# A change to a kernel

A Trainium2 kernel in raw Bass for eight cores. Each change is traced through the code before it is run; then its result is given, and at the end why.

## The inputs

From the reference program:

~~~python
D_MODEL = 1024
BATCH = 8
SEQ = 2048
DEPTH = 1
DEC_BATCH = 128
DEC_SEQ = 8
N_MEM = 256
D_A = 384
D_B = 384
N_XHEADS = 4
XHEAD_DIM = 64
D_X = N_XHEADS * XHEAD_DIM
D_MIX = D_A + D_B + D_X
CONV_A = 3
CONV_B = 31
SPLIT_SIZES = (D_A, D_A, D_A, D_A, D_B, D_B, D_B, D_X, D_X)
D_IN = 4 * D_A + 3 * D_B + 2 * D_X
EPS = 1e-6
def setup_inputs(seed: int = 0) -> dict:
    key = jax.random.key(seed)
    ks = jax.random.split(key, 24)
    f32 = jnp.float32
    nrm = lambda k, shape, s: jax.random.normal(k, shape, f32) * s
    return {
        "x_prompt": nrm(ks[0], (BATCH, SEQ, D_MODEL), 1.0),
        "x_sample": nrm(ks[1], (DEC_BATCH, DEC_SEQ, D_MODEL), 1.0),
        "state_conv_a": nrm(ks[2], (DEPTH, DEC_BATCH, CONV_A - 1, D_A), 1.0),
        "state_conv_b": nrm(ks[3], (DEPTH, DEC_BATCH, CONV_B - 1, D_B), 0.5),
        "cache_mem_k": nrm(ks[4], (DEPTH, DEC_BATCH, N_MEM, N_XHEADS, XHEAD_DIM), 1.0),
        "cache_mem_v": nrm(ks[5], (DEPTH, DEC_BATCH, N_MEM, N_XHEADS, XHEAD_DIM), 1.0),
        "mem_prompt": nrm(ks[6], (BATCH, N_MEM, D_MODEL), 1.0),
        "g_norm": 1.0 + nrm(ks[7], (DEPTH, D_MODEL), 0.02),
        "w_in": nrm(ks[8], (DEPTH, D_MODEL, D_IN), D_MODEL ** -0.5),
        "w_conv_a": nrm(ks[9], (DEPTH, CONV_A, D_A), CONV_A ** -0.5),
        "b_conv_a": nrm(ks[10], (DEPTH, D_A), 0.01),
        "w_conv_b": nrm(ks[11], (DEPTH, CONV_B, D_B), CONV_B ** -0.5),
        "b_conv_b": nrm(ks[12], (DEPTH, D_B), 0.01),
        "ln_g": 1.0 + nrm(ks[13], (DEPTH, D_B), 0.02),
        "ln_b": nrm(ks[14], (DEPTH, D_B), 0.01),
        "w_out": nrm(ks[15], (DEPTH, D_MIX, D_MODEL), D_MIX ** -0.5),
        "g_mem": 1.0 + nrm(ks[16], (DEPTH, D_MODEL), 0.02),
        "w_mem_k": nrm(ks[17], (DEPTH, D_MODEL, D_X), D_MODEL ** -0.5),
        "w_mem_v": nrm(ks[18], (DEPTH, D_MODEL, D_X), D_MODEL ** -0.5),
        "g_final": 1.0 + nrm(ks[19], (D_MODEL,), 0.02),
    }
~~~

## The kernel

This version passes the check below. Parts that the changes do not touch are left out, as marked.

~~~python
import numpy as np
import concourse.bass as bass
import concourse.mybir as mybir
from concourse.bass_utils import run_bass_kernel_spmd
from contextlib import ExitStack
F32 = mybir.dt.float32
BF16 = mybir.dt.bfloat16
AF = mybir.ActivationFunctionType
ALU = mybir.AluOpType
AXX = mybir.AxisListType.X
EPS = 1e-6
NCORES = 8
COL = {"bg": 0, "cg": 384, "v": 768, "za": 1152, "ab": 1536, "gb": 1920, "zb": 2304, "q": 2688, "zx": 2944}
CHUNKS = [(g, j) for j in range(3) for g in ("gb", "ab")] + [("q", 0), ("q", 1), ("zx", 0), ("zx", 1)]
CHUNKS += [("zb", j) for j in range(3)] + [(g, j) for j in range(3) for g in ("cg", "v", "za", "bg")]
CH = {c: i for i, c in enumerate(CHUNKS)}
MUL = {"ab": 0.5, "q": 0.125}
# ... lines 18 to 21 left out
PREP = [("p", 0, t) for t in range(4)] + [("s", 0, 0), ("m", 0, 0), ("m", 0, 1)]
PREP += [("p", b, t) for b in (1, 2, 3) for t in range(4)]
NP = {k: i for i, k in enumerate(PREP)}
S = "s"
OUT = [(b, t) for b in (0, 1, 2) for t in range(4)] + [(S, 0)] + [(3, t) for t in range(4)]
NO = {k: i for i, k in enumerate(OUT)}
NEXT = [PREP[7:11], PREP[11:15], PREP[15:19], []]
LAST_HALVES = (slice(0, 512), slice(512, 1024))
# ... lines 30 to 32 left out
S_BANKS = [("s_" + g, [(g, j) for j in range(3)]) for g in ("gb", "ab")] + [("s_qz", [("q", 0), ("q", 1), ("zx", 0), ("zx", 1)])]
S_BANKS += [("s_" + g, [(g, j) for j in range(3)]) for g in ("zb", "cg", "v", "za", "bg")]
ACT_S = ["tanh", "q", "zb", "cg", "za", "conv", "lnsilu"]
# ... lines 36 to 60 left out
    def wait_ge(self, sem, n):
        if n > self.seen.get(sem.name, 0):
            self.seen[sem.name] = n
            self.engine.wait_ge(sem, n)
def build_nc():
# ... lines 66 to 76 left out
    cols = din("cols", (128, C_END))
# ... lines 78 to 84 left out
    yp = dout("yp", (2048, 1024))
    ys = dout("ys", (128, 1024))
# ... lines 87 to 97 left out
    with ExitStack() as es:
# ... lines 99 to 102 left out
        win = T("win", (128, 25, 8, 128), BF16)
        wout = T("wout", (128, 8, 1024), BF16)
        hT = [T("hT%d" % i, (128, 8, 512), BF16) for i in range(2)]
# ... lines 106 to 159 left out
        ubuf_s = hT[1][:].rearrange("p a b -> p (a b)")[:, 0:3 * UW].rearrange("p (j w) -> p j w", w=UW)
# ... lines 161 to 174 left out
        v_xh, v_ht, v_resid, v_norm, v_win, v_mem = sem("x_scaled"), sem("h_copy"), sem("resid"), sem("y_norm"), sem("w_cast_dve"), sem("mem_v")
# ... lines 176 to 180 left out
        d_idf, d_gfin, d_cst, d_sca, d_scb, d_wout, d_zero = (sem("dma_" + n) for n in ("ident", "gfin", "cst", "sca", "scb", "wout", "zero"))
# ... lines 182 to 185 left out
        d_y = [sem("dma_y%d" % i) for i in range(4)]
# ... lines 187 to 194 left out
        def x_tile(k):
            n = NP[k]
# ... lines 197 to 203 left out
        def x_res(k):
            n = NO[k]
            return stg[:, n % 4, :], d_res[n % 4], 16 * (n // 4 + 1)
# ... lines 207 to 221 left out
        def bank_read(k):
            s = k[0]
            if s == "gb":
                return c_tanh, by3(*k[1:])
            if s == "ab":
# ... lines 227 to 231 left out
            if s == "zb":
# ... lines 233 to 253 left out
            if s == "out":
                return v_resid, 2 * NO[k[1:3]] + k[3] + 1
            if s == "ht":
                return v_ht, NP[k[1:]] + 1
# ... lines 258 to 269 left out
            return {"s_gb": (c_s, ACT_S["tanh"]), "s_ab": (v_s, DVE_S["glu32"]), "s_qz": (c_s, ACT_S["q"]), "s_zb": (c_s, ACT_S["zb"]),
                    "s_cg": (c_s, ACT_S["cg"]), "s_v": (v_s, DVE_S["cgv"]), "s_za": (c_s, ACT_S["za"]), "s_bg": (v_s, DVE_S["bg"]),
                    "s_conv": (c_s, ACT_S["conv"]), "s_lnst": (v_s, DVE_S["lnvar"]), "s_ln": (v_s, DVE_S["lnx"])}[s]
        def free_bank(on, *key):
            i = bank.add(*key)
            old = bank.before(*key)
            if old is not None:
                on.wait_ge(*bank_read(old))
            return pb[i]
        def bank_of(*key):
            return pb[bank.slot(*key)]
        def fills(i, *key):
            fill_at[key] = len(fill_at) + 1
            i.then_inc(filled, 1)
        def full(*key):
            return filled, fill_at[key]
        def u_out(e, on, b, j):
            if b == S:
# ... lines 288 to 292 left out
        def u_in(e, on, b):
            n = {0: 1, S: 1, 1: 2, 2: 3, 3: 4}[b]
            if b == S:
                on.wait_ge(*full("out", 0, 3, 1))
            elif b:
                on.wait_ge(*full("out", b - 1, 3, 1))
            if b == 1:
                on.wait_ge(*full("s_conv"))
                on.wait_ge(d_uw0[2], 16)
            for j in range(3):
                on.wait_ge((d_uw0 if b == 0 else d_uw)[j], 16 * n)
                for t in range(4):
                    q = slice(32 * t, 32 * t + 32)
                    if b == S:
                        src = uds[128 * j:128 * j + 128, t:t + 608].rearrange("(g c) w -> c g w", c=32)
                        e.dma_start(out=u4_s[q, j, :, 0:608], in_=src).then_inc(d_u4[j], 16)
                    else:
                        w = 540 - (t == 3)
                        src = ud[128 * j:128 * j + 128, 512 * b + t:512 * b + t + w].rearrange("(g c) w -> c g w", c=32)
                        e.dma_start(out=u4[q, j, :, 0:w], in_=src).then_inc((d_u4 if b else d_u40)[j], 16)
        def tensor_program(pe):
            on = Waits(pe)
            def transposes(kind, b, t):
                p = free_bank(on, "ht", kind, b, t)[:].bitcast(BF16).rearrange("p (k c) -> p k c", c=128)
                n = NP[kind, b, t]
                on.wait_ge(v_idb, 1)
                on.wait_ge(v_xh, n + 1)
# ... lines 320 to 336 stand in the diff
                if b == 0:
                    on.wait_ge(d_u40[j], 64)
                else:
                    on.wait_ge(d_u4[j], 64 * (b + 1))
                for m in range(8):
                    for i4 in range(4):
                        i = pe.matmul(p[32 * i4:32 * i4 + 32, :], lhsT=w4[:, (4 * j + i4) * 8 + m, :], rhs=u4[:, j, i4, 4 * m:4 * m + 512],
                                      start=(m == 0), stop=(m == 7))
                fills(i, "conv", b, j)
            def scores(b, t):
                banks = [free_bank(on, "sc", b, t, hp) for hp in range(2)]
                on.wait_ge(c_q, by2(b, 1))
                on.wait_ge(c_mem, 4)
                for jx in range(2):
                    for hp in range(2):
# ... lines 352 to 354 left out
                        if jx == 1:
                            fills(i, "sc", b, t, hp)
            def turn_p(b, t):
                p = free_bank(on, "pt", b, t)[:].bitcast(BF16).rearrange("p (h c) -> p h c", c=128)
# ... lines 359 to 361 left out
                fills(i, "pt", b, t)
            def weighted(b):
                on.wait_ge(v_pt, by4(b, 3))
                on.wait_ge(v_mem, 2)
                for jx in range(2):
                    p = free_bank(on, "o", b, jx)
# ... lines 368 to 372 left out
                    fills(i, "o", b, jx)
            def ln_stats(b):
                p = free_bank(on, "lnst", b)
# ... lines 376 to 384 left out
                fills(i, "lnst", b)
            def ln_spread(b):
                for key, col, s in (("lnr", 2, g_lnr), ("lnm", 3, v_lnnb)):
                    p = free_bank(on, key, b)
# ... lines 389 to 391 left out
                    fills(i, key, b)
            def out_proj(b, tiles):
                o = outT_s if b == S else outT
                for grp in (tiles,):
                    banks = {(t, half): free_bank(on, "out", b, t, half) for t in grp for half in range(2)}
                    on.wait_ge(d_wout, 16)
                    for ks in ((0, 1, 6, 7), (2, 3, 4, 5)):
                        for t in grp:
                            for half in range(2):
                                for k in ks:
                                    if b == S:
# ... lines 403 to 412 left out
                                if ks[0] == 2:
                                    fills(i, "out", b, t, half)
            def memory_kv():
                for mt in range(2):
                    p = free_bank(on, "mkv", mt)
                    for c in range(4):
                        on.wait_ge(*w_cast(NW["m", c]))
                    on.wait_ge(v_ht, NP["m", 0, 1] + 1)
                    for k in range(8):
                        i = pe.matmul(p[:], lhsT=mT[:, k, mt * 128:(mt + 1) * 128], rhs=wkv[:, :, k, :], start=(k == 0), stop=(k == 7))
                    fills(i, "mkv", mt)
                for jx in range(2):
                    p = free_bank(on, "mkt", jx)
                    for k in range(8):
                        i = pe.matmul(p[:, 0:256], lhsT=wkv[:, jx, k, :], rhs=mT[:, k, :], start=(k == 0), stop=(k == 7))
                    fills(i, "mkt", jx)
            def project_s(key, chunks):
                p = free_bank(on, key)
                on.wait_ge(v_ht, NP["s", 0, 0] + 1)
                for n, c in enumerate(chunks):
                    for k in range(8):
                        i = pe.matmul(p[:, n * 128:(n + 1) * 128], lhsT=win[:, CH[c], k, :], rhs=hT_s[:, k, :], start=(k == 0), stop=(k == 7))
                fills(i, key)
            def conv_s():
                p = free_bank(on, "s_conv")
# ... lines 438 to 443 left out
                fills(i, "s_conv")
            def ln_stats_s():
                p = free_bank(on, "s_lnst")
# ... lines 447 to 451 left out
                fills(i, "s_lnst")
            def ln_spread_s():
                p = free_bank(on, "s_ln")
                on.wait_ge(g_lnrs, 1)
                on.wait_ge(v_s, DVE_S["lnnb"])
                for n in range(2):
                    i = pe.transpose(out=p[:, n * 128:(n + 1) * 128], in_=lnt_s[:, 0, 2 + n:3 + n].to_broadcast([128, 128]), identity=idf[:])
                fills(i, "s_ln")
            def scores_s(g):
                p = free_bank(on, "s_sc", g)
# ... lines 462 to 467 left out
                fills(i, "s_sc", g)
            def turn_p_s(g):
                p = free_bank(on, "s_pt", g)[:].bitcast(BF16).rearrange("p (h c) -> p h c", c=128)
# ... lines 471 to 473 left out
                fills(i, "s_pt", g)
            def weighted_s(g):
                p = free_bank(on, "s_pv", g)
                on.wait_ge(v_pts, g + 1)
                on.wait_ge(d_kv[1], 16 * (g + 1))
                for mc in range(2):
                    for s in range(4):
                        i = pe.matmul(p[32 * s:32 * s + 32, 0:256], lhsT=pT_s[:, mc, 32 * s:32 * s + 32], rhs=skv[:, 1, s, mc * 256:(mc + 1) * 256],
                                      start=(mc == 0), stop=(mc == 1))
                fills(i, "s_pv", g)
            def heads_s(g):
                p = free_bank(on, "s_o", g)
                on.wait_ge(v_om, g + 1)
                for jx in range(2):
                    i = pe.matmul(p[:, jx * 32:(jx + 1) * 32], lhsT=om[:, jx * 128:(jx + 1) * 128], rhs=cst[:, C_SEL:C_SEL + 32], start=True, stop=True)
# ... lines 489 to 501 stand in the diff
                    heads_s(GROUP[b - 1] + 1)
                project(b, "gb", 2)
                project(b, "ab", 2)
                if b == 3:
                    out_proj(S, (0,))
                project(b, "q", 0)
                project(b, "q", 1)
                if b == 1:
# ... lines 510 to 523 stand in the diff
                    memory_kv()
                if g0 is not None:
# ... lines 526 to 533 stand in the diff
                turn_p(b, 0)
                scores(b, 2)
                if g0 is not None:
                    turn_p_s(g0)
                conv(b, 2)
                project(b, "v", 0)
                turn_p(b, 1)
                scores(b, 3)
                if nxt:
                    transposes(*nxt[0])
                project(b, "za", 0)
                if g0 is not None:
                    weighted_s(g0)
                turn_p(b, 2)
                project(b, "bg", 0)
                ln_stats(b)
                if g0 is not None:
                    heads_s(g0)
                project(b, "cg", 1)
# ... lines 553 to 555 left out
                project(b, "v", 1)
                weighted(b)
                project(b, "za", 1)
                project(b, "bg", 1)
# ... lines 560 to 564 left out
                project(b, "cg", 2)
                project(b, "v", 2)
                project(b, "za", 2)
                project(b, "bg", 2)
# ... lines 569 to 579 left out
        def scalar_program(act):
            on = Waits(act)
            E_ORDER = [(hp, jx) for hp in range(2) for jx in range(2)]
            def square_x(kind, b, t):
                k = (kind, b, t)
                n = NP[k]
                x, s, v = x_tile(k)
                on.wait_ge(s, v)
                if xh_before(n) is not None:
                    on.wait_ge(*full("ht", *PREP[xh_before(n)]))
                if n >= 8:
                    on.wait_ge(g_rsn, n - 7)
                act.activation(out=xh_of(n), in_=x, func=AF.Square, accum_out=ssn[:, n % 8:n % 8 + 1]).then_inc(c_ssq, 1)
            def cast_w(i):
                kind, c = WSEQ[i]
                on.wait_ge(*w_loaded(i))
                act.activation(out=win[:, c].rearrange("p k w -> p (k w)"), in_=stg[:, WSLOT[i], :], func=AF.Copy,
                               scale=MUL.get(CHUNKS[c][0], 1.0)).then_inc(c_win, 1)
            def tanh(b, j):
# ... lines 599 to 604 left out
                on.wait_ge(*full("gb", b, j))
                act.activation(out=th[j % 2][:], in_=bank_of("gb", b, j)[:], func=AF.Tanh, scale=0.5).then_inc(c_tanh, 1)
            def copy_q(b, j):
# ... lines 608 to 610 left out
                act.activation(out=qT[:, j, :], in_=bank_of("q", b, j)[:], func=AF.Copy).then_inc(c_q, 1)
            def gate_x(b, j):
# ... lines 613 to 615 left out
                act.activation(out=szx[j][:], in_=bank_of("zx", b, j)[:], func=AF.Silu).then_inc(c_zx, 1)
            def gate_b(b, j):
# ... lines 618 to 621 left out
                on.wait_ge(*full("zb", b, j))
                act.activation(out=szb[j], in_=bank_of("zb", b, j)[:], func=AF.Silu).then_inc(c_zb, 1)
            def copy_cg(b, j):
# ... lines 625 to 630 left out
                act.activation(out=th[j % 2][:], in_=bank_of("cg", b, j)[:], func=AF.Copy).then_inc(c_cg, 1)
            def gate_a(b, j):
# ... lines 633 to 641 left out
                act.activation(out=sza[j % 2][:], in_=bank_of("za", b, j)[:], func=AF.Silu).then_inc(c_za, 1)
            def exps(b, t):
# ... lines 644 to 651 left out
                for hp, jx in E_ORDER:
                    h = 2 * jx + hp
                    on.wait_ge(v_max, 2 * by4(b, t) - 1 + hp)
                    act.activation(out=p_t[:, t % 2, h * 256:(h + 1) * 256], in_=bank_of("sc", b, t, hp)[:, jx * 256:(jx + 1) * 256],
                                   func=AF.Exp, bias=nmx[:, t, hp, jx:jx + 1], accum_out=lsum[:, t, hp, jx:jx + 1]).then_inc(c_exp, 1)
            def conv_out(b, j):
                p = bank_of("conv", b, j)
# ... lines 659 to 664 left out
                if j == 2 and b:
                    on.wait_ge(c_sq2, NO[b - 1, 3] + 1)
# ... lines 667 to 673 left out
            def out_square(b, t):
                n = NO[b, t]
# ... lines 676 to 680 left out
                if b != S:
                    on.wait_ge(*full("lnst", b))
                act.activation(out=yq[2], in_=x_res((b, t))[0], func=AF.Square, accum_out=ss2[:, n % 4:n % 4 + 1]).then_inc(c_sq2, 1)
            def memory_out():
                for mt in range(2):
                    on.wait_ge(*full("mkv", mt))
                    act.activation(out=sza[mt][:], in_=bank_of("mkv", mt)[:], func=AF.Copy).then_inc(c_mem, 1)
                for jx in range(2):
                    on.wait_ge(*full("mkt", jx))
                    act.activation(out=KT[:, jx, :], in_=bank_of("mkt", jx)[:, 0:256], func=AF.Copy).then_inc(c_mem, 1)
                for mt in range(2):
                    on.wait_ge(c_mem, mt + 1)
                    rows = slice(mt * 128, mt * 128 + 128)
                    act.dma_start(out=o_pk[rows, :], in_=sza[mt][:, 0:256]).then_inc(d_pkv[mt], 16)
                    act.dma_start(out=o_pv[rows, :], in_=sza[mt][:, 256:512]).then_inc(d_pkv[mt], 16)
            def front_s():
                on.wait_ge(v_glu, by3(0, 2))
                on.wait_ge(*full("s_gb"))
                act.activation(out=th[0][:, 0:384], in_=bank_of("s_gb")[:, 0:384], func=AF.Tanh, scale=0.5).then_inc(c_s, 1)
                on.wait_ge(*full("s_qz"))
                act.activation(out=szx_s[:], in_=bank_of("s_qz")[:, 256:512].rearrange("p (j w) -> p j w", w=128), func=AF.Silu)
                on.wait_ge(g_set, 5)
                for jx in range(2):
                    for hp in range(2):
                        h, po = 2 * jx + hp, 64 * hp
                        i = act.activation(out=qbd[po:po + 64, jx, :, 8 * h:8 * h + 8],
                                           in_=seqs(bank_of("s_qz")[po:po + 64, jx * 128:(jx + 1) * 128], 8), func=AF.Copy)
                i.then_inc(c_s, 1)
            def gates_s():
                on.wait_ge(*full("o", 0, 1))
                on.wait_ge(*full("s_zb"))
                act.activation(out=szb_s, in_=bank_of("s_zb")[:, 0:384].rearrange("p (j w) -> p j w", w=128), func=AF.Silu).then_inc(c_s, 1)
                on.wait_ge(v_cgv, by3(0, 2))
                on.wait_ge(*full("s_cg"))
                act.activation(out=th[1][:, 0:384], in_=bank_of("s_cg")[:, 0:384], func=AF.Copy).then_inc(c_s, 1)
                on.wait_ge(v_outa, by3(0, 2))
                on.wait_ge(*full("s_za"))
                act.activation(out=sza[0][:, 0:384], in_=bank_of("s_za")[:, 0:384], func=AF.Silu).then_inc(c_s, 1)
            def conv_out_s():
                on.wait_ge(*full("o", 0, 1))
                on.wait_ge(*full("s_conv"))
                for j in range(3):
                    p = bank_of("s_conv")[:, j * 128:(j + 1) * 128]
# ... lines 724 to 726 left out
            def ln_silu_s():
                on.wait_ge(v_s, DVE_S["lnx"])
                for j in range(3):
                    i = act.activation(out=yy_s[:, j, :], in_=yy_s[:, j, :], func=AF.Silu, scale=cst[:, C_LNG + j:C_LNG + j + 1],
                                       bias=cst[:, C_LNB + j:C_LNB + j + 1])
                i.then_inc(c_s, 1)
            def exps_s(g):
# ... lines 734 to 737 left out
                act.activation(out=p_s[:], in_=bank_of("s_sc", g)[:, 0:256], func=AF.Exp, bias=nmx_s[:, g:g + 1],
                               accum_out=lsum_s[:, g:g + 1]).then_inc(c_exps, 1)
            act.dma_start(out=idf[:], in_=ident_d[:, :]).then_inc(d_idf, 16)
            act.dma_start(out=cst[:], in_=cols[:, :]).then_inc(d_cst, 16)
# ... lines 742 to 744 left out
            for t in range(4):
                square_x("p", 0, t)
            on.wait_ge(d_cst, 16)
            for i in range(4):
                cast_w(i)
            for b in range(4):
                g0 = GROUP.get(b)
                nxt = NEXT[b]
                for j in range(3):
                    tanh(b, j)
                    if b == 0 and j < 2:
                        cast_w(4 + j)
                if b == 3:
                    out_square(S, 0)
                if b:
                    for k in nxt[:2]:
# ... lines 761 to 775 stand in the diff
                    square_x(*nxt[1])
                if g0 is not None:
                    exps_s(g0)
                for t in range(3):
                    exps(b, t)
# ... lines 781 to 788 stand in the diff
                gate_a(b, 0)
                copy_cg(b, 1)
                if nxt:
                    square_x(*nxt[3])
                gate_a(b, 1)
                if g0 is not None:
                    exps_s(g0 + 1)
                copy_cg(b, 2)
                ln_silu(b, 0)
                gate_a(b, 2)
                ln_silu(b, 1)
                ln_silu(b, 2)
                if b == 0:
                    gates_s()
                for t in range(4):
                    out_square(b, t)
        def vector_program(dve):
# ... lines 806 to 811 left out
            def scale_x(kind, b, t):
                k = (kind, b, t)
                n = NP[k]
                on.wait_ge(g_rsn, n + 1)
                dve.tensor_scalar(out=xh_of(n), in0=x_tile(k)[0], scalar1=rsn[:, n % 8:n % 8 + 1], scalar2=None,
                                  op0=ALU.mult).then_inc(v_xh, 1)
            def copy_h(kind, b, t):
                k = (kind, b, t)
                src = bank_of("ht", *k)[:].bitcast(BF16).rearrange("p (k c) -> p k c", c=128)
                on.wait_ge(d_cst, 16)
                on.wait_ge(*full("ht", *k))
                if kind == "m":
                    dve.tensor_copy(out=mT[:, :, t * 128:(t + 1) * 128], in_=src).then_inc(v_ht, 1)
                    return
                if kind == "s":
                    dst = hT_s[:]
                else:
                    dst = hT[b % 2][:, :, t * 128:(t + 1) * 128]
# ... lines 830 to 834 left out
                dve.tensor_tensor(out=dst, in0=src, in1=cst[:, C_GN:C_GN + 8].unsqueeze(2).to_broadcast([128, 8, 128]), op=ALU.mult).then_inc(v_ht, 1)
            def cast_w(i):
                kind, c = WSEQ[i]
                on.wait_ge(*w_loaded(i))
                if kind == "w":
                    j = dve.tensor_scalar(out=win[:, c].rearrange("p k w -> p (k w)"), in0=stg[:, WSLOT[i], :], scalar1=MUL.get(CHUNKS[c][0], 1.0), scalar2=None, op0=ALU.mult)
                else:
                    j = dve.tensor_tensor(out=wkv[:, c], in0=stg[:, WSLOT[i], :].rearrange("p (k w) -> p k w", k=8),
                                          in1=cst[:, C_GM:C_GM + 8].unsqueeze(2).to_broadcast([128, 8, 128]), op=ALU.mult)
                j.then_inc(v_win, 1)
            def glu(b, j):
# ... lines 846 to 850 left out
                on.wait_ge(*full("ab", b, j))
                p = bank_of("ab", b, j)
# ... lines 853 to 857 left out
            def score_max(b, t):
                if b:
                    on.wait_ge(c_exp, 4 * by4(b - 1, t))
                for hp in range(2):
                    on.wait_ge(*full("sc", b, t, hp))
                    dve.tensor_reduce(out=nmx[:, t, hp, :], in_=bank_of("sc", b, t, hp)[:].rearrange("p (a m) -> p a m", m=256), axis=AXX,
# ... lines 864 to 872 left out
            def turned_p(b, t):
                if b == 0:
                    on.wait_ge(*w_cast(16))
                    on.wait_ge(*w_cast(11))
                else:
                    on.wait_ge(*full("o", b - 1, 1))
                if b == 1:
                    on.wait_ge(v_s, DVE_S["outb"])
                on.wait_ge(*full("pt", b, t))
                src = bank_of("pt", b, t)[:].bitcast(BF16).rearrange("p (h c) -> p h c", c=128)
                dve.tensor_copy(out=pT[:, :, t * 128:(t + 1) * 128], in_=src).then_inc(v_pt, 1)
# ... lines 884 to 886 left out
            def conv_a_in(b, j):
# ... lines 888 to 893 left out
                n = step(dve.tensor_tensor(out=bv[:, 2:514], in0=th[j % 2][:], in1=bank_of("v", b, j)[:], op=ALU.mult))
                on.wait_ge(v_self, n)
                dve.tensor_copy(out=cvh[:, j, :], in_=bv[:, 512:514]).then_inc(v_cgv, 1)
            def conv_a(b, j):
# ... lines 898 to 909 left out
                dve.tensor_tensor(out=z[:], in0=z[:], in1=bank_of("bg", b, j)[:], op=ALU.mult).then_inc(v_bgz, 1)
# ... lines 911 to 925 left out
            def ln_elem(b):
                pr, pm = bank_of("lnr", b), bank_of("lnm", b)
# ... lines 928 to 939 left out
            def attn_out(b, jx):
# ... lines 941 to 943 left out
                dve.tensor_tensor(out=outT[:, 6 + jx, :], in0=szx[jx][:], in1=bank_of("o", b, jx)[:], op=ALU.mult).then_inc(v_outx, 1)
            def out_norm(b, t):
                n = NO[b, t]
                x = x_res((b, t))[0]
                on.wait_ge(d_gfin, 16)
                on.wait_ge(g_rs2, n + 1)
                for h in LAST_HALVES if (b, t) == (3, 3) else (slice(0, 1024),):
                    dve.scalar_tensor_tensor(out=x[:, h], in0=x[:, h], scalar=rs2[:, n % 4:n % 4 + 1], in1=gfin[:, h], op0=ALU.mult,
                                             op1=ALU.mult).then_inc(v_norm, 1)
            def out_resid(b, t):
                x, s, v = x_res((b, t))
                on.wait_ge(s, v)
                for half in range(2):
                    on.wait_ge(*full("out", b, t, half))
                    h = slice(half * 512, half * 512 + 512)
                    dve.tensor_tensor(out=x[:, h], in0=x[:, h], in1=bank_of("out", b, t, half)[:], op=ALU.add).then_inc(v_resid, 1)
            def glu_s():
# ... lines 961 to 963 left out
                t, p = th[0][:, 0:384], bank_of("s_ab")[:, 0:384]
                for j in range(3):
                    h = slice(j * 128, j * 128 + 128)
# ... lines 967 to 970 left out
            def conv_a_s():
# ... lines 972 to 978 left out
                n = step(dve.tensor_tensor(out=cb_s[:, :, :, 2:10], in0=r4(th[1][:, 0:384]), in1=r4(bank_of("s_v")[:, 0:384]), op=ALU.mult))
# ... lines 980 to 993 left out
                dve.tensor_tensor(out=z, in0=z, in1=bank_of("s_bg")[:, 0:384], op=ALU.mult).then_inc(v_s, 1)
# ... lines 995 to 1000 left out
            def ln_elem_s():
                p = bank_of("s_ln")
                on.wait_ge(*full("s_ln"))
                n = step(dve.tensor_tensor(out=yy_s, in0=yy_s, in1=p[:, 0:128].unsqueeze(1).to_broadcast([128, 3, 128]), op=ALU.mult))
                on.wait_ge(v_self, n)
                dve.tensor_tensor(out=yy_s, in0=yy_s, in1=p[:, 128:256].unsqueeze(1).to_broadcast([128, 3, 128]), op=ALU.add).then_inc(v_s, 1)
            def out_b_s():
                on.wait_ge(c_s, ACT_S["lnsilu"])
                dve.tensor_tensor(out=outT_s[:, 3:6, :], in0=yy_s, in1=szb_s, op=ALU.mult).then_inc(v_s, 1)
            def score_max_s(g):
                on.wait_ge(*full("s_sc", g))
                dve.tensor_reduce(out=nmx_s[:, g:g + 1], in_=bank_of("s_sc", g)[:, 0:256], axis=AXX, op=ALU.max, negate=True).then_inc(v_maxs, 1)
# ... lines 1013 to 1017 left out
            def turned_p_s(g):
# ... lines 1019 to 1021 left out
                dve.tensor_copy(out=pT_s[:], in_=bank_of("s_pt", g)[:].bitcast(BF16).rearrange("p (h c) -> p h c", c=128)[:, 0:2, :]).then_inc(v_pts, 1)
            def mask_o_s(g):
# ... lines 1024 to 1026 left out
                dve.tensor_tensor(out=om[:].rearrange("p (h d) -> p h d", d=64), in0=bank_of("s_pv", g)[:, 0:256].rearrange("p (h d) -> p h d", d=64),
                                  in1=cst[:, C_MASK:C_MASK + 4].unsqueeze(2).to_broadcast([128, 4, 64]), op=ALU.mult).then_inc(v_om, 1)
            def attn_out_s(g):
                on.wait_ge(*full("s_o", g))
                dve.tensor_tensor(out=outT_s[:, 6:8, 32 * g:32 * g + 32], in0=szx_s[:, :, 32 * g:32 * g + 32],
                                  in1=bank_of("s_o", g)[:, 0:64].rearrange("p (j w) -> p j w", w=32), op=ALU.mult).then_inc(v_outxs, 1)
            dve.memset(cvh[:], 0.0)
            on.wait_ge(d_idf, 16)
            dve.tensor_copy(out=idb[:], in_=idf[:]).then_inc(v_idb, 1)
            for t in range(4):
                scale_x("p", 0, t)
                if t:
                    copy_h("p", 0, t - 1)
            copy_h("p", 0, 3)
            cast_w(6)
            for b in range(4):
                g0 = GROUP.get(b)
                nxt = NEXT[b]
                for j in range(3):
                    glu(b, j)
                    if b == 0:
                        cast_w(7 + j)
                    if j == 1 and b - 1 in GROUP:
                        attn_out_s(GROUP[b - 1] + 1)
                if b == 3:
                    out_resid(S, 0)
# ... lines 1053 to 1068 stand in the diff
                    for mt in range(2):
                        on.wait_ge(*full("mkv", mt))
                        on.wait_ge(c_mem, mt + 1)
                        dve.tensor_copy(out=V[:, mt, :], in_=bank_of("mkv", mt)[:, 256:512]).then_inc(v_mem, 1)
                else:
                    for k in nxt[:2]:
                        scale_x(*k)
                if b == 1:
                    y_bf16_s()
                    on.wait_ge(*full("s_lnst"))
# ... lines 1079 to 1097 stand in the diff
                score_max(b, 2)
                turned_p(b, 0)
                norm_p(b, 1)
                if g0 is not None:
                    turned_p_s(g0)
                y_bf16(b, 1)
                conv_a_in(b, 0)
                score_max(b, 3)
                turned_p(b, 1)
                norm_p(b, 2)
                if nxt:
                    copy_h(*nxt[0])
                y_bf16(b, 2)
                if g0 is not None:
                    mask_o_s(g0)
                turned_p(b, 2)
                norm_p(b, 3)
                conv_a(b, 0)
                on.wait_ge(*full("lnst", b))
# ... lines 1117 to 1127 stand in the diff
                    copy_h(*nxt[1])
                    scale_x(*nxt[3])
                for jx in range(2):
                    attn_out(b, jx)
                conv_a_in(b, 1)
                conv_a(b, 1)
                if g0 is not None:
                    score_max_s(g0 + 1)
                ln_elem(b)
                if nxt:
                    copy_h(*nxt[2])
                if g0 is not None:
                    norm_p_s(g0 + 1)
                out_b(b, 0)
                conv_a_in(b, 2)
                conv_a(b, 2)
# ... lines 1144 to 1158 left out
        def pool_program(pool):
            on = Waits(pool)
            own = [0]
            def rsqrt(dst, src, mul, n_src, done):
                pool.tensor_scalar(out=dst, in0=src, scalar1=mul, scalar2=EPS, op0=ALU.mult, op1=ALU.add).then_inc(g_self, 1)
                own[0] += 1
                on.wait_ge(g_self, own[0])
                pool.tensor_tensor(out=dst, in0=dst, in1=nhalf[:, 0:n_src], op=ALU.pow).then_inc(done, 1)
            def rsqrt_x(kind, b, t):
                n = NP[kind, b, t]
                on.wait_ge(c_ssq, n + 1)
                if n >= 8:
                    on.wait_ge(v_xh, n - 7)
                rsqrt(rsn[:, n % 8:n % 8 + 1], ssn[:, n % 8:n % 8 + 1], 1.0 / 1024, 1, g_rsn)
            def taps(j):
                on.wait_ge(d_cst, 16)
                on.wait_ge(g_w4, j)
                c = slice(C_WC4 + 32 * j, C_WC4 + 32 * j + 32)
                pool.tensor_tensor(out=w4[:, 32 * j:32 * j + 32, :], in0=cst[:, C_E4:C_E4 + 32].unsqueeze(1).to_broadcast([128, 32, 32]),
                                   in1=cst[:, c].unsqueeze(2).to_broadcast([128, 32, 32]), op=ALU.mult).then_inc(g_w4, 1)
            def load_wa(i):
                c = slice(13 + 4 * i, 17 + 4 * i)
                pool.dma_start(out=win[:, c].rearrange("p c k w -> p c (k w)"), in_=w_in[:, c, :], max_dma_last_dim=4096).then_inc(d_wa[i], 16)
            def load_kv(g, part):
# ... lines 1183 to 1204 stand in the diff
            on.wait_ge(g_set, 3)
            pool.memset(u4[96:128, :, :, 539:540], 0.0).then_inc(g_set, 1)
            on.wait_ge(g_set, 4)
            pool.memset(qbd[:], 0.0).then_inc(g_set, 1)
            on.wait_ge(g_set, 5)
            pool.dma_start(out=ud_v[:, :, 0:30], in_=zt[:, :, 0:30]).then_inc(d_zero, 16)
            for t in range(4):
                rsqrt_x("p", 0, t)
            on.wait_ge(d_zero, 16)
            for b in range(4):
                g0 = GROUP.get(b)
                nxt = NEXT[b]
                if b == 0:
                    for j in range(3):
# ... lines 1219 to 1227 stand in the diff
                    pool.dma_start(out=wout[:], in_=w_out[:, :, :], max_dma_last_dim=4096).then_inc(d_wout, 16)
                if b == 3:
                    out_round(S)
                    pool.dma_start(out=o_sb_old[:, :, :], in_=scb_rows[:, 8:30, :]).then_inc(d_small[4], 16)
                for k in nxt[:2]:
                    rsqrt_x(*k)
                if b == 1:
                    on.wait_ge(v_s, DVE_S["lnvar"])
                    rsqrt(lnt_s[:, :, 2], lnt_s[:, :, 1], 1.0, 1, g_lnrs)
                if g0 is not None:
                    on.wait_ge(*full("s_sc", g0))
                    load_kv(g0 + 1, 0)
                if nxt:
                    rsqrt_x(*nxt[2])
                if g0 is not None:
# ... lines 1243 to 1259 left out
        def sync_program(sp):
            on = Waits(sp)
            def load_x(kind, b, t):
                k = (kind, b, t)
                n = NP[k]
                x, s, v = x_tile(k)
                if n >= 4:
                    on.wait_ge(v_xh, x_before(n) + 1)
                src = {"p": xp, "m": mem, "s": xs}[kind]
                r = b * 512 + t * 128
                sp.dma_start(out=x, in_=src[r:r + 128, :]).then_inc(s, 16)
            def load_w(i):
                kind, c = WSEQ[i]
                if w_before(i) is not None:
                    on.wait_ge(*w_cast(w_before(i)))
                sp.dma_start(out=stg[:, WSLOT[i], :], in_=(w_in if kind == "w" else w_mem)[:, c, :]).then_inc(d_w[WSLOT[i]], 16)
            def load_res(b, t):
                n = NO[b, t]
                x, s, v = x_res((b, t))
                if n < 4:
                    on.wait_ge(*w_cast(12 + n))
                else:
# ... lines 1282 to 1295 stand in the diff
                load_x(*k)
            for j in range(3):
                u_out(sp, on, S, j)
            on.wait_ge(v_s, DVE_S["glu32"])
# ... lines 1300 to 1305 stand in the diff
                for k in NEXT[b][2:]:
                    load_x(*k)
                if b == 0:
# ... lines 1309 to 1319 stand in the diff
                    u_in(sp, on, S)
            on.wait_ge(v_glu, by3(3, 2))
            sp.dma_start(out=o_pb[:, :, :], in_=u32[:]).then_inc(d_small[1], 16)
            on.wait_ge(v_cgv, by3(3, 2))
            sp.dma_start(out=o_pa[:, :, :], in_=cvh[:]).then_inc(d_small[2], 16)
            for t in range(4):
                n = NO[3, t]
                for i, h in enumerate(LAST_HALVES if t == 3 else (slice(0, 1024),)):
                    on.wait_ge(v_norm, n + 1 + i)
                    sp.dma_start(out=yp[1536 + 128 * t:1664 + 128 * t, h], in_=x_res((3, t))[0][:, h]).then_inc(d_yl[t + i], 16)
            for sl in range(4):
                sp.wait_ge(d_y[sl], 16 * sum(1 for o in OUT if NO[o] % 4 == sl and o[0] != 3))
            for i in range(5):
                sp.wait_ge(d_yl[i], 16)
            for i in range(5):
                sp.wait_ge(d_small[i], 16)
            for i in range(2):
                sp.wait_ge(d_pkv[i], 32)
# ... lines 1338 to 1360 left out
def kernel(x_prompt, x_sample, state_conv_a, state_conv_b, cache_mem_k, cache_mem_v, mem_prompt,
# ... lines 1362 to 1370 left out
    cols = np.zeros((128, C_END), np.float32)
    cols[:, C_GN:C_GN + 8] = f(g_norm)[0].reshape(8, 128).T
    cols[:, C_GM:C_GM + 8] = f(g_mem)[0].reshape(8, 128).T
    for c, a in ((C_BCB, b_conv_b), (C_LNG, ln_g), (C_LNB, ln_b), (C_BCA, b_conv_a)):
        cols[:, c:c + 3] = f(a)[0].reshape(3, 128).T
    cols[:, C_WCA:C_WCA + 9] = f(w_conv_a)[0].reshape(3, 3, 128).transpose(2, 1, 0).reshape(128, 9)
    taps = np.zeros((32, 384), np.float32)
    taps[0:31] = f(w_conv_b)[0]
    cols[:, C_WC4:C_WC4 + 96] = taps.reshape(8, 4, 12, 32).transpose(1, 3, 2, 0).reshape(128, 96)
    row = np.arange(128)
    cols[row, C_E4 + row % 32] = 1.0
    cols[row, C_SEL + 8 * (row // 32) + row % 8] = 1.0
    cols[row, C_MASK + row // 8 % 4] = 1.0
    order = [(COL[g] + 128 * j) // 128 for g, j in CHUNKS]
    w_mem = np.concatenate([f(w_mem_k)[0], f(w_mem_v)[0]], axis=1)
    shared = dict(
        w_in=chunked(f(w_in)[0], order), w_mem=chunked(w_mem, [0, 1, 2, 3]),
        w_out=np.ascontiguousarray(f(w_out)[0].reshape(8, 128, 1024).transpose(1, 0, 2)),
        cols=cols, g_final=f(g_final), ident=np.eye(128, dtype=np.float32),
# ... lines 1390 to 1410 left out
    y_prompt = np.stack([R[c]["yp"] for c in range(NCORES)], 0)
    y_sample = np.concatenate([R[c]["ys"].reshape(16, 8, 1024) for c in range(NCORES)], 0)
# ... lines 1413 to 1420 left out
~~~

## The check

Each version is built for the chip and then run in the instruction-level simulator with its race detector on. The run must end, and the outputs must be finite and agree with the reference within bounds. A version can fail by a data race, a semaphore race, a deadlock, NaN or inf, wrong values, a read of memory that it has not written, or a refusal by the build. The simulator fills memory that was never written with NaN and refuses most reads of bytes that still belong to an earlier tile. The race detector takes semaphore waits and drains, with what follows from them, as order. Queue order serves between TensorE's matmuls and transposes, except in the row-tile case below; on another engine it does not order a compute instruction's write after an earlier compute instruction's read, whatever the distance. It also counts as data races, when nothing orders them, two engines on one PSUM bank and 32-partition quadrant, reads included; two matmuls from different row tiles of one tiling mode into one bank and quadrant; and two Pool instructions in which different Q7 cores both read or both write the same 16 partitions, the cores being counted from each operand's start partition. A wait on an engine's compute instruction covers its earlier compute instructions. Most reads of SBUF or PSUM bytes last written under another tensor's name are refused, padding included.

## Change 1, to the kernel above

~~~diff
--- before.py
+++ after.py
@@ -320,17 +320,18 @@
                 for k in range(8):
                     i = pe.transpose(out=p[:, k, :], in_=xh_of(n)[:, k * 128:(k + 1) * 128], identity=idb[:])
                 fills(i, "ht", kind, b, t)
-            def project(b, g, j):
-                p = free_bank(on, g, b, j)
+            def project(b, g, j, cols=slice(0, 512)):
+                p = free_bank(on, g, b, j) if cols.start == 0 else bank_of(g, b, j)
                 c = CH[g, j]
-                on.wait_ge(v_ht, NP["p", b, 3] + 1)
+                on.wait_ge(v_ht, NP["p", b, cols.stop // 128 - 1] + 1)
                 if c < 13:
                     on.wait_ge(*w_cast(NW["w", c]))
                 else:
                     on.wait_ge(d_wa[(c - 13) // 4], 16)
                 for k in range(8):
-                    i = pe.matmul(p[:], lhsT=win[:, c, k, :], rhs=hT[b % 2][:, k, :], start=(k == 0), stop=(k == 7))
-                fills(i, g, b, j)
+                    i = pe.matmul(p[:, cols], lhsT=win[:, c, k, :], rhs=hT[b % 2][:, k, cols], start=(k == 0), stop=(k == 7))
+                if cols.stop == 512:
+                    fills(i, g, b, j)
             def conv(b, j):
                 p = free_bank(on, "conv", b, j)
                 on.wait_ge(g_w4, j + 1)
@@ -489,13 +490,19 @@
                 fills(i, "s_o", g)
             for t in range(4):
                 transposes("p", 0, t)
-            on.wait_ge(d_idf, 16)
-            on.wait_ge(d_cst, 16)
             for b in range(4):
                 g0 = GROUP.get(b)
                 nxt = NEXT[b]
-                project(b, "gb", 0)
-                project(b, "ab", 0)
+                if b == 0:
+                    project(b, "gb", 0, slice(0, 256))
+                    project(b, "ab", 0, slice(0, 256))
+                    on.wait_ge(d_idf, 16)
+                    on.wait_ge(d_cst, 16)
+                    project(b, "gb", 0, slice(256, 512))
+                    project(b, "ab", 0, slice(256, 512))
+                else:
+                    project(b, "gb", 0)
+                    project(b, "ab", 0)
                 project(b, "gb", 1)
                 project(b, "ab", 1)
                 if b - 1 in GROUP:
@@ -510,14 +517,18 @@
                     conv_s()
                 project(b, "zx", 0)
                 project(b, "zx", 1)
-                project(b, "zb", 0)
+                if b == 0:
+                    transposes("s", 0, 0)
                 if b == 1:
                     ln_stats_s()
+                project(b, "zb", 0)
+                if b == 0:
+                    transposes("m", 0, 0)
                 project(b, "zb", 1)
+                if b == 1:
+                    ln_spread_s()
                 project(b, "zb", 2)
                 if b == 0:
-                    transposes("s", 0, 0)
-                    transposes("m", 0, 0)
                     transposes("m", 0, 1)
                     for key, chunks in S_BANKS[:3]:
                         project_s(key, chunks)
@@ -526,8 +537,6 @@
                     scores_s(g0)
                 scores(b, 0)
                 conv(b, 0)
-                if b == 1:
-                    ln_spread_s()
                 scores(b, 1)
                 conv(b, 1)
                 project(b, "cg", 0)
@@ -761,15 +770,18 @@
                         square_x(*k)
                 copy_q(b, 0)
                 copy_q(b, 1)
+                if b == 0:
+                    for k in PREP[4:7]:
+                        square_x(*k)
                 if b == 1:
                     conv_out_s()
                 gate_x(b, 0)
                 gate_x(b, 1)
                 for j in range(3):
                     gate_b(b, j)
-                if b == 0:
-                    for k in PREP[4:7]:
-                        square_x(*k)
+                if b == 1:
+                    ln_silu_s()
+                if b == 0:
                     front_s()
                     square_x(*nxt[0])
                     memory_out()
@@ -781,8 +793,6 @@
                     conv_out(b, t)
                     if t == 1:
                         copy_cg(b, 0)
-                    if b == 1 and t == 0:
-                        ln_silu_s()
                 exps(b, 3)
                 if nxt:
                     square_x(*nxt[2])
@@ -1053,16 +1063,16 @@
                     out_norm(S, 0)
                 if b == 0:
                     cast_w(10)
+                    scale_x("s", 0, 0)
                     cast_w(11)
+                    scale_x("m", 0, 0)
                     cast_w(12)
-                    scale_x("s", 0, 0)
-                    scale_x("m", 0, 0)
                     copy_h("s", 0, 0)
                     scale_x("m", 0, 1)
+                    cast_w(13)
                     copy_h("m", 0, 0)
-                    cast_w(13)
+                    cast_w(14)
                     copy_h("m", 0, 1)
-                    cast_w(14)
                     glu_s()
                     cast_w(15)
                     cast_w(16)
@@ -1079,19 +1089,18 @@
                     ln_var(lnt_s, v_s, bank_of("s_lnst")[:, 0:2].rearrange("p (t w) -> p t w", w=2))
                     on.wait_ge(g_lnrs, 1)
                     ln_nb(lnt_s, v_s)
+                    ln_elem_s()
                 if g0 is not None:
                     score_max_s(g0)
                 score_max(b, 0)
                 if b == 0:
                     scale_x(*nxt[0])
                 if b == 1:
-                    ln_elem_s()
+                    out_b_s()
                 score_max(b, 1)
                 if g0 is not None:
                     norm_p_s(g0)
                 norm_p(b, 0)
-                if b == 1:
-                    out_b_s()
                 y_bf16(b, 0)
                 if b == 0:
                     scale_x(*nxt[1])
@@ -1117,11 +1126,11 @@
                 if b:
                     on.wait_ge(*full("lnm", b - 1))
                 ln_var(lnt, v_lnvar, bank_of("lnst", b)[:, 0:8].rearrange("p (t w) -> p t w", w=2))
+                turned_p(b, 3)
                 if g0 is not None:
                     attn_out_s(g0)
                 if nxt:
                     scale_x(*nxt[2])
-                turned_p(b, 3)
                 on.wait_ge(g_lnr, b + 1)
                 ln_nb(lnt, v_lnnb)
                 if nxt:
@@ -1183,22 +1192,12 @@
                 src = (ck, cv)[part]
                 pool.dma_start(out=skv[:, part, :, :], in_=src[:, 4 * g:4 * g + 4, :], max_dma_last_dim=4096).then_inc(d_kv[part], 16)
             def out_round(b):
-                nt = 1 if b == S else 4
-                def store(t):
-                    n = NO[b, t]
-                    on.wait_ge(v_norm, n + 1)
-                    dst = ys[:, :] if b == S else yp[b * 512 + t * 128:b * 512 + (t + 1) * 128, :]
-                    pool.dma_start(out=dst, in_=x_res((b, t))[0]).then_inc(d_y[n % 4], 16)
-                for t in range(nt):
+                for t in range(1 if b == S else 4):
                     n = NO[b, t]
                     on.wait_ge(c_sq2, n + 1)
                     if n >= 4:
                         on.wait_ge(v_norm, n - 3)
                     rsqrt(rs2[:, n % 4:n % 4 + 1], ss2[:, n % 4:n % 4 + 1], 1.0 / 1024, 1, g_rs2)
-                    if t and b != 3:
-                        store(t - 1)
-                if b != 3:
-                    store(nt - 1)
             pool.memset(nhalf[:], -0.5).then_inc(g_set, 1)
             pool.memset(ones[:], 1.0).then_inc(g_set, 1)
             pool.memset(zt[:], 0.0).then_inc(g_set, 1)
@@ -1219,9 +1218,9 @@
                         u_out(pool, on, 0, j)
                         taps(j)
                     pool.dma_start(out=ubuf_s, in_=scb[:, :, :], max_dma_last_dim=4096).then_inc(d_scb, 16)
+                    u_in(pool, on, 0)
                     for k in PREP[4:7]:
                         rsqrt_x(*k)
-                    u_in(pool, on, 0)
                     on.wait_ge(*w_loaded(13))
                     for i in range(3):
                         load_wa(i)
@@ -1282,14 +1281,19 @@
                     on.wait_ge(d_y[n % 4], 16 * (n // 4))
                 src = xs[:, :] if b == S else xp[b * 512 + t * 128:b * 512 + (t + 1) * 128, :]
                 sp.dma_start(out=x, in_=src).then_inc(s, 16)
+            def store_y(b, t):
+                n = NO[b, t]
+                on.wait_ge(v_norm, n + 1)
+                dst = ys[:, :] if b == S else yp[b * 512 + t * 128:b * 512 + (t + 1) * 128, :]
+                sp.dma_start(out=dst, in_=x_res((b, t))[0]).then_inc(d_y[n % 4], 16)
             for t in range(4):
                 load_x("p", 0, t)
-            for i in range(13):
+            for i in range(8):
                 load_w(i)
             load_x("s", 0, 0)
             load_x("m", 0, 0)
             load_x("m", 0, 1)
-            for i in range(13, 17):
+            for i in range(8, 17):
                 load_w(i)
             sp.dma_start(out=cvh_s[:], in_=sca[:, :, :]).then_inc(d_sca, 16)
             for k in NEXT[0][:2]:
@@ -1300,6 +1304,8 @@
             sp.dma_start(out=o_sb_new[:, :, :], in_=us32).then_inc(d_small[3], 16)
             for b in range(4):
                 if b:
+                    for t in range(4):
+                        store_y(b - 1, t)
                     for j in range(3):
                         u_out(sp, on, b, j)
                     u_in(sp, on, b)
@@ -1309,11 +1315,13 @@
                     on.wait_ge(d_wout, 16)
                     sp.dma_start(out=gfin[:], in_=g_final.partition_broadcast(128)).then_inc(d_gfin, 16)
                 for t in range(4):
+                    if (b, t) == (3, 3):
+                        store_y(S, 0)
                     load_res(b, t)
+                    if (b, t) == (2, 3):
+                        load_res(S, 0)
                 for k in NEXT[b + 1][:2] if b < 3 else []:
                     load_x(*k)
-                if b == 2:
-                    load_res(S, 0)
                 if b == 0:
                     on.wait_ge(v_s, DVE_S["cgv"])
                     sp.dma_start(out=o_sa[:, :, :], in_=cvh_s[:]).then_inc(d_small[0], 16)
~~~

### Trace

1. Hunks in order.
- `project` takes `cols`; banks gb/ab, `fills`, `v_ht` thresholds.
- Block 0 issues gb0 and ab0 in halves, with the `d_idf`/`d_cst` waits between.
- PE: `transposes("s",0,0)` and `("m",0,0)` move among the zb projections; `ln_spread_s` moves to after zb1. PSUM bank order changes.
- ACT: squares of PREP[4:7] move before `conv_out_s`/`gate_x`; `ln_silu_s` moves to after `gate_b`.
- DVE: scale/cast/copy interleaving; `ln_elem_s` and `out_b_s` move earlier; `turned_p(b,3)` moves before `attn_out_s`.
- Pool: `out_round` loses its stores; `u_in(pool, on, 0)` now precedes the three `rsqrt_x`.
- SP: 8 weight loads, then s/m/m, then 8..16; new `store_y` (`d_y`, `stg` slots n%4); `load_res(S, 0)` moves into the residual loop of b = 2.

2. Split projection. `start=(k == 0)` runs on p[:, 0:256], then ab, then p[:, 256:512] of the gb bank. Does the second start spoil the first half? The Trainium skill (PSUM) says a starting matmul clears the bank's written bits, not its data. The first half has finished its eight matmuls and never accumulates again, so 0:256 survives. `v_ht` thresholds: NP["p",0,1]+1 = 2 for the first half, 4 for the second; `copy_h` t writes columns t*128, so 2 covers 0:256. The `fills` comes only at stop 512, and TensorE matmuls complete in program order, so a reader waiting on it sees both halves. The bank is taken once, at `cols.start == 0`.

3. Moved s/m transposes in block 0. Could PE and DVE wait on each other? PE at ht s waits v_xh 5. DVE gives it with `scale_x("s",0,0)` after `cast_w(10)`, needing g_rsn 5, which needs c_ssq 5 from ACT after `copy_q(0,1)`. Pool reaches `rsqrt_x` after `u_in(pool, on, 0)`, which waits on d_uw0 from Pool's own `u_out` calls on block 0's glu output; the three `glu` calls precede `cast_w(10)`. ACT needs q1 from PE, issued before zx. DVE then runs cast 11, scale m0, cast 12, `copy_h("s")`, scale m1, matching PE's order ht s, zb0, ht m0, zb1, zb2, ht m1. v_xh and v_ht still count 5, 6, 7 in NP order. The body of `bank`, and the slots of xh, are left out; the printed waits show no cycle.

4. SP weight and x order. `load_w(6)` and `load_w(7)` may wait on early casts by ACT, which among the weights depend only on 0 to 5. `load_x("s")` waits on v_xh of an earlier tile. `w_before` is left out; each slot's weight loads keep their order because i still ascends. No stall shows.

5. Sample LayerNorm in b = 1. PE: `ln_stats_s`, zb0, zb1, then `ln_spread_s`, waiting g_lnrs 1 and v_s lnnb. DVE: `y_bf16_s`, `ln_var` after full s_lnst, `ln_nb`, `ln_elem_s` on full s_ln. Pool's `rsqrt` into g_lnrs waits lnvar. ACT's `ln_silu_s` waits lnx; ahead of it are `gate_b(1,2)` and so zb2, which PE issues after the spread without needing `ln_silu_s` in any printed line. DVE's `out_b_s` waits lnsilu, and ACT gets there without waiting for `score_max(1,1)`. The order lnvar, lnnb, lnx, outb is unchanged, so the v_s counts hold.

6. `turned_p(b,3)` before `attn_out_s`: it needs full pt (b,3), and v_pt still counts t = 0..3 in order. The move makes v_pt earlier for `weighted`.

7. `store_y` on SP. d_y is now raised only by SP, since Pool's stores are gone. The residual guard is `on.wait_ge(d_y[n % 4], 16 * (n // 4))` for n >= 4. Does each load find its store already issued on the same queue?
- b = 0: n = 0..3 take the `w_cast` branch.
- b = 1: `store_y(0, t)` for n = 0..3 raises each d_y to 16; `load_res(1, t)`, n = 4..7, waits 16. Satisfied.
- b = 2: `store_y(1, t)` for n = 4..7 raises each to 32; `load_res(2, t)`, n = 8..11, waits 32. Satisfied.
- Then at (b, t) == (2, 3): `load_res(S, 0)`. OUT places (S, 0) after twelve entries, so n = 12, slot 0, and the wait is d_y[0] >= 16*3 = 48.

8. Who brings d_y[0] to 48? Increments to slot 0 come from n = 0, 4, 8 and 12. n = 8 is (2, 0), issued by `store_y(b - 1, t)` under `if b:` with b = 3, t = 0. That stands on SP's own stream after the b = 2 body, so behind the wait. At the wait d_y[0] is at most 32. `Waits` skips only thresholds already seen; the largest seen for d_y[0] is 32, so the 48 is emitted.

9. Could another engine supply it? The removed Pool lines `pool.dma_start(out=dst, ...).then_inc(d_y[n % 4], 16)` were the supplier before: Pool could store (2, 0) while SP stood at the wait. The rewritten `out_round` contains only `rsqrt`. The final `sp.wait_ge(d_y[sl], ...)` for slot 0 expects 4 stores, namely n = 0, 4, 8, 12, so no extra source is intended. SP therefore stops for ever.

10. What stalls behind it: `load_x` for NEXT[3] is empty, but `u_out(sp, on, 3, j)` and `u_in(sp, on, 3)` are never issued, so PE's `conv(3, 0)` waits on `d_u4[j]` >= 64*4 without end. DVE's `out_resid(S, 0)` in b = 3 waits for a residual load never issued.

11. The other end: `store_y(S, 0)` precedes `load_res(3, 3)`, n = 16, slot 0, threshold 64. That order would be right, but it is never reached.

12. Weighing. The split projection, the transposes and the LayerNorm moves close on printed waits. The SP self-wait is certain on every schedule: queue position of `load_res(S, 0)` precedes the only store able to raise d_y[0] from 32 to 48. No earlier race or bad value was found. The forecast is a hang on SP in block 2.

Verdict before the run: it deadlocks (chance of passing: 3 in 100).

### Result

The version deadlocked.

~~~text
DeadlockException: Deadlock detected!
simulate(): machine quiescent with 5 timeline(s) still parked — deadlock:
  Core 0: SP waits for an instruction of its own.
  Core 0: SP is stuck at I-4707 (EventSemaphore, just before kernel.py:1283): dma_y0 (Sem175) is 32 and must be >= 48. SP I-4710 (DMACopy, kernel.py:1288) would add 16, but comes 3 instructions after this wait, on the same engine; 1 more instruction would add to it.
  Core 0: PE is stuck at I-2404 (EventSemaphore, just before kernel.py:332): resid (Sem128) is 24 and must be >= 25. DVE I-4108 (TensorTensor, kernel.py:969) would add 1, but comes 2 instructions after I-4106, where DVE is stuck; 9 more instructions would add to it.
  Core 0: ACT is stuck at I-3247 (EventSemaphore, just before kernel.py:692): resid (Sem128) is 24 and must be >= 26. DVE I-4108 (TensorTensor, kernel.py:969) would add 1, but comes 2 instructions after I-4106, where DVE is stuck; 9 more instructions would add to it.
  Core 0: DVE is stuck at I-4106 (EventSemaphore, just before kernel.py:969): dma_res0 (Sem171) is 48 and must be >= 64. SP I-4708 (DMACopy, kernel.py:1283) would add 16, but comes 1 instruction after I-4707, where SP is stuck; 1 more instruction would add to it.
  Core 0: PL is stuck at I-4502 (EventSemaphore, just before kernel.py:1172): out_square (Sem112) is 12 and must be >= 13. ACT I-3249 (Activation, kernel.py:692) would add 1, but comes 2 instructions after I-3247, where ACT is stuck; 4 more instructions would add to it.
~~~

## Trying a fix

Step 8 of the trace found this fault: `dma_y0` stands at 32 and must reach 48, while SP I-4710, the store of tile (2, 0), comes three instructions after I-4707. `load_res(S, 0)` therefore belongs directly behind `store_y(2, 0)` in block 3.

~~~diff
--- before.py
+++ after.py
@@ -1307,4 +1307,6 @@
                     for t in range(4):
                         store_y(b - 1, t)
+                        if (b, t) == (3, 0):
+                            load_res(S, 0)
                     for j in range(3):
                         u_out(sp, on, b, j)
@@ -1319,6 +1321,4 @@
                         store_y(S, 0)
                     load_res(b, t)
-                    if (b, t) == (2, 3):
-                        load_res(S, 0)
                 for k in NEXT[b + 1][:2] if b < 3 else []:
                     load_x(*k)
~~~

The store of n = 8 raises `d_y[0]` to 48 before the load waits for it, and DVE's `out_resid(S, 0)` then gets its tile. `store_y(S, 0)` brings 64 before `load_res(3, 3)`. The main risk is the left-out place of `out_norm(2, t)`: `out_square` at 12 makes it likely that these norms precede DVE's stop. Races in block 3, not yet run to its end, are a smaller risk. Chance of passing: 88 in 100.

The patched version passed the check.

The run confirms the order argued for: with `load_res(S, 0)` behind `store_y(2, 0)`, all cores end and the values agree; the patched version was not run on a chip. The patch cures the fault and gives up only the load's place in block 2's residual loop. Issuing `store_y(2, 0)` there, ahead of the load, is another candidate. The forecast leaned on the left-out place of `out_norm(2, t)`.

## Why change 1 failed

A wait that only later instructions of the same engine can meet never ends. The passing kernel also issued `load_res(S, 0)` in trip b = 2, but Pool did the store, so SP could stand and wait. A chip would be expected to hang as well (not run): the DMA page of the Trainium skill says the wait is held on the issuing sequencer before dispatch.

The trace in hindsight. The forecast before the first run was right, and by the right cause. Steps 8 and 9 decided it: 32 against 48, with no other engine raising the semaphore.

Step 10 is false in "PE's `conv(3, 0)` waits on `d_u4[j]`": PE never gets that far. The message holds it at `resid` 24, needing 25, which is 2 * 12 + 0 + 1, the read of the bank of `out` (S, 0, 0).

Step 12 holds in "the only store able to raise d_y[0] from 32 to 48": the one more instruction that the message counts is the store of n = 12, which SP issues after that of n = 8 and which would take the count from 48 to 64.

Step 4 leaned on the left-out `w_before`, step 3 on left-out slots. The patched version keeps those reorderings and passes the check, so the doubts in steps 2 to 6 are settled for the simulator.

To carry over. When stores that raise a semaphore move onto the queue that also waits on it, count, for each wait in that queue's order, the increments already issued ahead of it, together with those that other engines can bring without waiting for something behind it. Do so too for loads moved out of the regular sequence such as `load_res(S, 0)`.
